# A change to a kernel

A Trainium2 kernel in Tile for eight cores. Each change is traced through the code before it is run; then its result is given, and at the end why.

## The inputs

From the reference program:

~~~python
D_MODEL = 1024
BATCH = 1
SEQ = 2048
DEPTH = 1
MIX_WIDTH = D_MODEL
ATT_WIDTH = MIX_WIDTH // 2
POOL_WIDTH = MIX_WIDTH - ATT_WIDTH
HEAD_DIM = 64
N_Q_HEADS = ATT_WIDTH // HEAD_DIM
N_KV_HEADS = 2
Q_PER_KV = N_Q_HEADS // N_KV_HEADS
KV_WIDTH = N_KV_HEADS * HEAD_DIM
Q_BLOCK = 128
GRID_W = 64
AXIS_ROPE_DIM = HEAD_DIM // 2
ROPE_THETA = 10000.0
POOL_WINDOWS = (2, 4, 8, 16)
N_POOL_GROUPS = len(POOL_WINDOWS)
POOL_GROUP_DIM = POOL_WIDTH // N_POOL_GROUPS
IN_PROJ_WIDTH = ATT_WIDTH + 2 * KV_WIDTH + POOL_WIDTH
D_FF = 2816
CONV_W = 3
N_MOD = 6
EPS = 1e-6
kernel_name = "hybrid_gqa_pool_convffn_adaln_block"
_drawn_inputs = setup_float32
def setup_float32(seed: int = 0) -> dict:
    key = jax.random.key(0)
    ks = jax.random.split(key, 16)
    f32 = jnp.float32
    nrm = lambda k, shape, s: jax.random.normal(k, shape, f32) * s
    return {
        "x": nrm(ks[0], (BATCH, SEQ, D_MODEL), 1.0),
        "c": nrm(ks[1], (BATCH, D_MODEL), 1.0),
        "w_ada": nrm(ks[2], (DEPTH, D_MODEL, N_MOD * D_MODEL), 0.5 * D_MODEL ** -0.5),
        "b_ada": nrm(ks[3], (DEPTH, N_MOD * D_MODEL), 0.01),
        "norm1_g": 1.0 + nrm(ks[4], (DEPTH, D_MODEL), 0.02),
        "w_in": nrm(ks[5], (DEPTH, D_MODEL, IN_PROJ_WIDTH), D_MODEL ** -0.5),
        "q_norm_g": 1.0 + nrm(ks[6], (DEPTH, HEAD_DIM), 0.02),
        "k_norm_g": 1.0 + nrm(ks[7], (DEPTH, HEAD_DIM), 0.02),
        "w_pool": nrm(ks[8], (DEPTH, N_POOL_GROUPS, POOL_GROUP_DIM, POOL_GROUP_DIM), POOL_GROUP_DIM ** -0.5),
        "pool_scale": 1.0 + nrm(ks[9], (DEPTH, POOL_WIDTH), 0.1),
        "w_out": nrm(ks[10], (DEPTH, MIX_WIDTH, D_MODEL), MIX_WIDTH ** -0.5),
        "norm2_g": 1.0 + nrm(ks[11], (DEPTH, D_MODEL), 0.02),
        "w_up": nrm(ks[12], (DEPTH, D_MODEL, 2 * D_FF), D_MODEL ** -0.5),
        "conv_w": nrm(ks[13], (DEPTH, CONV_W, 2 * D_FF), CONV_W ** -0.5),
        "conv_b": nrm(ks[14], (DEPTH, 2 * D_FF), 0.01),
        "w_down": nrm(ks[15], (DEPTH, D_FF, D_MODEL), D_FF ** -0.5),
    }
def setup_float32(seed=0):
    import zlib
    import numpy as np
    out = dict(_drawn_inputs(seed))
    spreads = {}
    factors = {'b_ada': 5.252,
     'norm1_g': 8.0,
     'q_norm_g': 8.0,
     'k_norm_g': 8.0,
     'pool_scale': 2.97,
     'norm2_g': 8.0,
     'conv_b': 34.441}
    for name, (base, spread) in spreads.items():
        noise = np.random.default_rng([zlib.crc32(name.encode()), seed]).standard_normal(out[name].shape)
        drawn = base * np.exp(spread * noise) if base else spread * noise
        out[name] = __import__('jax').numpy.asarray(drawn.astype(out[name].dtype))
    for name, factor in factors.items():
        out[name] = (out[name] * factor).astype(out[name].dtype)
    return out
def setup_inputs():
    return {k: jnp.asarray(v).astype(jnp.bfloat16) for k, v in setup_float32(0).items()}
~~~

## The kernel

This version passes the check below. Parts that the changes do not touch are left out, as marked.

~~~python
import numpy as np
import concourse.bass as bass
from concourse import mybir
from concourse.libnrt import PhysicalAddress, get_dma_mask_from_physical, logical_to_physical_core_id
F32 = mybir.dt.float32
BF = mybir.dt.bfloat16
FH = mybir.dt.float16
ACT = mybir.ActivationFunctionType
ALU = mybir.AluOpType
AX = mybir.AxisListType
NC = 8
T = 2048
D = 1024
TL = T // NC
KC = D // 128
# ... lines 16 to 18 left out
GRP = [list(range(NC))]
WINS = (2, 4, 8, 16)
MA = 16
MSC = 128.0
# ... lines 23 to 25 left out
def _table():
# ... lines 27 to 34 left out
    tab = np.zeros((NC, 128, 464), np.float32)
    for r in range(NC):
        tab[r, :, 0:128] = np.eye(128)
        tab[r, :, 128:256] = rope[r * TL + order[0:128]]
        tab[r, :, 256:384] = rope[r * TL + order[128:256]]
        for i in range(8):
            tab[r, :, 384 + i] = 1.0 if r * TL - 8 + i >= 0 else 0.0
            tab[r, :, 392 + i] = 1.0 if r * TL + TL + i < T else 0.0
        for g, w in enumerate(WINS):
            for i in range(16):
                q = r * TL + (i if i < 8 else TL - 16 + i)
                lo, hi = max(q - w // 2, 0), min(q + w // 2 - 1, T - 1)
                tab[r, :, 400 + g * 16 + i] = w / (hi - lo + 1)
    return tab.reshape(NC * 128, 464)
def kernel(tc, ins, outs):
# ... lines 50 to 53 left out
    def after(inst, prev):
        tc.add_manual_dep(inst.ins, prev.ins.name, sync_dep, reason="order of loads")
        return inst
    with (
        tc.sbuf_pool(name="c", bufs=1) as cp,
        tc.sbuf_pool(name="xw", bufs=1, reuse_waits="tile") as xp,
        tc.sbuf_pool(name="uw", bufs=1, reuse_waits="tile") as up_,
    ):
        pid = nc.sync.partition_id()
        pid_a = nc.scalar.partition_id()
# ... lines 64 to 82 stand in the diff
        nc.sync.dma_start(out=wa[:, 0 : 2 * D], in_=ins["w_ada"][0, :, 0 : 2 * D])
        xt = [cp.tile([128, D], BF, name=f"xt{i}") for i in range(2)]
        xh = cp.tile([16, D], BF, name="xh")
        tab = cp.tile([128, 464], F32, name="tab")
        base = nc.sync.snap(pid * TL)
        nc.sync.dma_start(out=xt[0][0:64, :], in_=x[0, bass.ds(base, 64), :])
        nc.sync.dma_start(out=xt[0][64:128, :], in_=x[0, bass.ds(base + 192, 64), :])
        nc.sync.dma_start(out=xt[1][:, :], in_=x[0, bass.ds(base + 64, 128), :])
        nc.scalar.dma_start(out=tab[:], in_=tab_d[bass.ds(nc.scalar.snap(pid_a * 128), 128), :])
        hl = nc.scalar.snap((pid_a * TL + (T - 8)) % T)
        hr = nc.scalar.snap((pid_a * TL + TL) % T)
# ... lines 94 to 98 left out
        r1 = cp.tile([68, 128], BF, name="r1")
        r2 = cp.tile([128, 128], BF, name="r2")
        r3 = cp.tile([48, 128], BF, name="r3")
        gqk = cp.tile([128, 2, 64], BF, name="gqk")
        cwr = ins["conv_w"][0].flatten().rearrange("(a b) -> a b", b=128)
        rows = lambda a: a.rearrange("(a b) -> a b", b=128)
        nc.gpsimd.dma_start(out=r1[0:48, :], in_=rows(ins["b_ada"][0, :]))
        nc.gpsimd.dma_start(out=r1[48:56, :], in_=rows(ins["norm1_g"][0, :]))
        nc.gpsimd.dma_start(out=r1[56:64, :], in_=rows(ins["norm2_g"][0, :]))
        nc.gpsimd.dma_start(out=r1[64:68, :], in_=rows(ins["pool_scale"][0, :]))
        nc.gpsimd.dma_start(out=gqk[:, 1, :], in_=ins["k_norm_g"][0:1, :].to_broadcast([128, 64]))
        nc.gpsimd.dma_start(out=gqk[:, 0, :], in_=ins["q_norm_g"][0:1, :].to_broadcast([128, 64]))
        wi = xp.tile([128, KC, 1280], BF, name="wi", offset=12288)
        wiv = ins["w_in"][0].rearrange("(k p) n -> p k n", p=128)
        nc.sync.dma_start(out=wi[:, :, 512:768], in_=wiv[:, :, 512:768])
        idh = cp.tile([128, 128], FH, name="idh")
# ... lines 115 to 122 stand in the diff
        nc.scalar.activation(ce[:], c_sb[:], ACT.Exp, scale=-1.0)
        nc.vector.tensor_scalar(ce[:], ce[:], 1e38, 1.0, ALU.min, ALU.add)
        cr = cp.tile([128, 1], F32, name="cr")
        nc.vector.reciprocal(cr[:], ce[:])
        ca = cp.tile([128, 1], FH, name="ca")
        nc.vector.tensor_mul(ca[:], c_sb[:], cr[:])
        mods = cp.tile([128, 48], F32, name="mods")
        ptl = cp.tile([128, 48], F32, name="ptl")
        pta = [cp.tile([128, NC, 16], F32, name="pta0"), cp.tile([128, NC, 32], F32, name="pta1")]
        def ada(i):
            lo, hi = ((0, 16), (16, 48))[i]
            ps = psV("ada")
            for t in range(lo, hi):
                nc.tensor.matmul(ps[:, t : t + 1], lhsT=wa[:, t * 128 : (t + 1) * 128], rhs=ca[:], start=True, stop=True)
            nc.vector.tensor_copy(ptl[:, lo:hi], ps[:, lo:hi])
# ... lines 138 to 141 left out
            nc.vector.tensor_reduce(mods[:, lo:hi], pta[i][:].rearrange("p r t -> p t r"), AX.X, ALU.add)
            nc.vector.tensor_add(mods[:, lo:hi], mods[:, lo:hi], cols[:, lo:hi])
            return trig
        cols = cp.tile([128, 68], F32, name="cols")
        cwc = cp.tile([128, 176], F32, name="cwc")
        pst = psT("rt", BF)
# ... lines 148 to 150 left out
        for o in (0, 256):
            after(nc.sync.dma_start(out=wi[:, :, o : o + 256], in_=wiv[:, :, o : o + 256]), trig)
        after(nc.sync.dma_start(out=wa[:, 2 * D : 6 * D], in_=ins["w_ada"][0, :, 2 * D : 6 * D]), trig)
        for o in (768, 1024):
            after(nc.sync.dma_start(out=wi[:, :, o : o + 256], in_=wiv[:, :, o : o + 256]), trig)
        wpl = cp.tile([128, 4, 128], BF, name="wpl")
        after(nc.sync.dma_start(out=wpl[:], in_=ins["w_pool"][0].rearrange("g c d -> c g d")), trig)
        n1, n2 = cols[:, 48:56], cols[:, 56:64]
        psc, cvb = cols[:, 64:68], cwc[:, 132:176]
# ... lines 160 to 175 stand in the diff
                nc.scalar.activation(sq[0:p], xx[0:p, :], ACT.Square, scale=1.0 / 32, accum_out=ms[0:p])
                r = rstd_of(ms[0:p], f"n1_{i}", 1, p)
# ... lines 178 to 187 stand in the diff
                    nc.scalar.activation(o, s, ACT.Identity, scale=a1[:, k : k + 1], bias=b1[:, k : k + 1])
            rg = cp.tile([128, 2, 2, 2, 64], F32, name="rg")
            gf = cp.tile([128, 2, 64], F32, name="gf")
            nc.gpsimd.tensor_copy(gf[:, 1, :], gqk[:, 1, :])
            nc.gpsimd.tensor_scalar(gf[:, 0, :], gqk[:, 0, :], 0.125, 0.0, ALU.mult, ALU.add)
            for z in (1, 0):
                for t in range(2):
                    nc.gpsimd.tensor_mul(rg[:, t, z, 0, :], rope[:, t, 0:64], gf[:, z, :])
                    sv = rope[:, t, 64:128].rearrange("p (a b i) -> p a b i", a=2, b=2)
                    gv = gf[:, z, :].rearrange("p (a b i) -> p a b i", a=2, b=2)
# ... lines 198 to 212 stand in the diff
                nc.vector.tensor_mul(t1v, pv, rg[:, t, z, 0, :].unsqueeze(1).to_broadcast([128, nh, 64]))
                p5 = ps.rearrange("p (h a b i) -> p h a b i", a=2, b=2, i=16)
                o5 = t2.rearrange("p (h a b i) -> p h a b i", a=2, b=2, i=16)
                s5 = rg[:, t, z, 1, :].rearrange("p (a b i) -> p a b i", a=2, b=2)
                for b in range(2):
                    nc.vector.tensor_mul(
                        o5[:, :, :, b, :], p5[:, :, :, 1 - b, :],
                        s5[:, :, b, :].unsqueeze(1).to_broadcast([128, nh, 2, 16]),
                    )
                nc.vector.tensor_add(t1, t1, t2)
            def mean_sq(ps, nh, name):
                sq = ep.tile([128, 512], F32, name="rsq", bufs=1, tag="rsq")
                nc.scalar.activation(sq[:, 0 : nh * 64], ps, ACT.Square, scale=0.125)
                ss = ep.tile([128, nh], F32, name=name)
                nc.vector.tensor_reduce(ss[:], sq[:, 0 : nh * 64].rearrange("p (h d) -> p h d", d=64), AX.X, ALU.add)
                return rstd_of(ss[:], name + "r", nh)
            kvp = [psA(f"kv{t}") for t in range(2)]
            for t in range(2):
                for k in range(KC):
                    nc.tensor.matmul(kvp[t][:, 0:256], lhsT=hT[:, k, t * 128 : (t + 1) * 128], rhs=wi[:, k, 512:768], start=k == 0, stop=k == KC - 1)
            kr = ep.tile([128, 2, 128], FH, name="kr")
# ... lines 234 to 240 stand in the diff
            kss = ep.tile([128, 4], F32, name="kss")
            nc.vector.tensor_reduce(kss[:], ksq[:].rearrange("p t (h d) -> p (t h) d", d=64), AX.X, ALU.add)
            kr_ = rstd_of(kss[:], "kss_r", 4)
            for t in range(2):
                nc.scalar.copy(mva[:, t, :, 0:64], kvp[t][:, 128:256].rearrange("p (g d) -> p g d", g=2))
            nc.vector.tensor_mul(
                kr[:].rearrange("p t (h d) -> p (t h) d", d=64), kt1[:].rearrange("p t (h d) -> p (t h) d", d=64),
                kr_[:].unsqueeze(2).to_broadcast([128, 4, 64]),
            )
            for t in range(2):
                nc.tensor.transpose(pt[:, t * 128 : (t + 1) * 128], kr[:, t, :], idh[:])
            nc.vector.tensor_copy(mk[:], pt[:, 0:256])
            with tc.collective(replica_groups=GRP, shared_outs=[KA[:], VA[:]], sems=2) as cc:
                i1 = cc.remote_dma_broadcast_einops(KA[0:64, :, 0, :], mk[0:64, :], remote_sem=cc.sems[0], repeat="R p f -> S p R f")
                i1 += cc.remote_dma_broadcast_einops(KA[64:128, :, 1, :], mk[64:128, :], remote_sem=cc.sems[0], repeat="R p f -> S p R f")
                i2 = cc.remote_dma_broadcast_einops(VA[:], mva[:].rearrange("p t g d -> p (t g d)"), remote_sem=cc.sems[1], repeat="R p f -> S p R f")
                cc.wait_inc(cc.sems[0], i1, acquire=[KA[:]])
                cc.wait_inc(cc.sems[1], i2, acquire=[VA[:]])
            trig = ada(1)
            chain = [trig] * 3
            def load(o, i):
# ... lines 262 to 271 stand in the diff
                    nc.tensor.matmul(ps[:], lhsT=hT[:, k, t * 128 : (t + 1) * 128], rhs=wi[:, k, 0:512], start=k == 0, stop=k == KC - 1)
                r = mean_sq(ps[:], 8, f"q{t}")
                t1 = ep.tile([128, 512], F32, name="rt1", bufs=1, tag="rt1")
                t2 = ep.tile([128, 512], F32, name="rt2", bufs=1, tag="rt2")
                rope_of(ps[:], 8, t, 0, t1[:], t2[:])
                nc.vector.tensor_mul(
# ... lines 278 to 284 stand in the diff
                nc.scalar.copy(qA[t][0:64, :, 0, :], ptv[0:64])
                nc.vector.tensor_copy(qA[t][64:128, :, 1, :], ptv[64:128])
            q_proj(0)
            hv = psh[:].rearrange("p (k c) -> p k c", k=KC)[:, :, 0:16]
            ht = ep.tile([128, KC, 16], F32, name="ht")
# ... lines 290 to 302 stand in the diff
                    mxs[u] = ep.tile([128, 2, 4], F32, name="mx", bufs=2, tag="mx")
# ... lines 304 to 338 stand in the diff
                pvv = pv[:, 0:130].rearrange("p (g d) -> p g d", g=2)
                rs = ep.tile([128, 2], F32, name="rs", bufs=2, tag="rs")
                nc.vector.reciprocal(rs[:], pvv[:, :, 64])
                nc.vector.tensor_mul(
                    att[t][:].rearrange("p (g j) d -> p g j d", g=2)[:, :, j, :], pvv[:, :, 0:64],
                    rs[:].unsqueeze(2).to_broadcast([128, 2, 64]),
                )
            up = up_.tile([128, 4, 272], F32, name="up", offset=57344)
            pooled = up_.tile([128, 4, TL], BF, name="pooled", offset=61696)
            catT = [ep.tile([128, KC, 128], BF, name=f"catT{t}") for t in range(2)]
            ends = lambda a: a.rearrange("p (a b) -> p a b", b=64)[:, 0:4:3, :]
            def pool_group(g):
                ps = psB("pool")
                for k in range(KC):
                    nc.tensor.matmul(ps[:, 0:272], lhsT=wi[:, k, 768 + g * 128 : 896 + g * 128], rhs=hT[:, k, :], start=k == 0, stop=k == KC - 1)
                u = up[:, g, :]
                nc.scalar.copy(ends(u[:, 8:264]), ps[:, 0:128].rearrange("p (a b) -> p a b", b=64))
                nc.scalar.copy(u[:, 72:200], ps[:, 128:256])
                nc.scalar.copy(u.rearrange("p (a b) -> p a b", b=8)[:, 0:34:33, :], ps[:, 256:272].rearrange("p (a b) -> p a b", b=8))
            wss = [up_.tile([128, 272], F32, name=f"ws{i}", offset=53504 + i * 1088) for i in range(3)]
            def pool_sums(g):
                u = up[:, g, :]
                ue = u.rearrange("p (a b) -> p a b", b=8)[:, 0:34:33, :]
                nc.gpsimd.tensor_mul(ue, ue, edge[:, 0:16].rearrange("p (a b) -> p a b", b=8))
                w = WINS[g]
                s, n, h = u, 272, 1
                while h < w:
                    d = wss[[1, 2, 4, 8].index(h) % 3]
                    nc.gpsimd.tensor_add(d[:, 0 : n - h], s[:, 0 : n - h], s[:, h:n])
                    s, n, h = d, n - h, h * 2
                o = 8 - w // 2
                eg = edge[:, 16 + g * 16 : 32 + g * 16]
                nc.gpsimd.tensor_mul(s[:, o : o + 8], s[:, o : o + 8], eg[:, 0:8])
                nc.gpsimd.tensor_mul(s[:, o + 248 : o + 256], s[:, o + 248 : o + 256], eg[:, 8:16])
                nc.gpsimd.tensor_scalar(s[:, o : o + 256], s[:, o : o + 256], 1.0 / w, 0.0, ALU.mult, ALU.add)
                nc.gpsimd.tensor_sub(pooled[:, g, :], s[:, o : o + 256], u[:, 8:264])
            def pool_mix(g):
                ps2 = psT("pmix", F32)
                nc.tensor.matmul(ps2[:, 0:256], lhsT=wpl[:, g, :], rhs=pooled[:, g, :], start=True, stop=True)
# ... lines 378 to 390 stand in the diff
                load(wo[:, k : k + 2, :], wov[:, k : k + 2, :])
            wuv = ins["w_up"][0].rearrange("(k p) (z n) -> p k z n", p=128, z=2)
            wua = [up_.tile([128, KC, 2, 256], BF, name=f"wua{i}", offset=i * 8192) for i in range(MA // 2)]
            for i in range(MA // 2):
                for z in range(2):
                    load(wua[i][:, :, z, :], wuv[:, :, z, i * 256 : (i + 1) * 256])
            wdv = ins["w_down"][0].rearrange("(k p) n -> p k n", p=128)
# ... lines 398 to 406 stand in the diff
                nc.tensor.transpose(pc[:, 128:176], r3[:, :], idb[0:48, 0:48])
                nc.scalar.copy(cwc[:], pc[:, 0:176])
            a2 = ep.tile([128, 8], F32, name="a2")
# ... lines 410 to 434 stand in the diff
                pt = psT("attT", BF)
                for i, k in enumerate(ks):
                    nc.tensor.transpose(pt[:, i * 128 : (i + 1) * 128], af[:, k * 128 : (k + 1) * 128], idb[:])
                for i, k in enumerate(ks):
                    nc.scalar.copy(catT[t][:, k, :], pt[:, i * 128 : (i + 1) * 128])
            def mix_part(t, n, ps, ks, first, last):
                for k in ks:
                    nc.tensor.matmul(ps[:], lhsT=catT[t][:, k, :], rhs=wo[:, k, n * 512 : (n + 1) * 512], start=first and k == ks[0], stop=last and k == ks[-1])
            def residual(t, n, ps, eng):
# ... lines 444 to 472 stand in the diff
                    elif k >= 4:
                        nc.scalar.activation(h2T[:, k, 65:193], s, ACT.Identity, scale=a2[:, k : k + 1], bias=b2[:, k : k + 1])
                    else:
                        nc.vector.tensor_scalar(h2T[:, k, 65:193], s, a2[:, k : k + 1], b2[:, k : k + 1], ALU.mult, ALU.add)
            def halo():
                nc.vector.tensor_copy(hm[:, 0:8], h2T[:, :, 1])
                nc.vector.tensor_copy(hm[:, 8:16], h2T[:, :, 256])
# ... lines 480 to 533 stand in the diff
            for z in range(2):
                nc.sync.dma_start(out=wub[:, :, z, :], in_=wuv[:, :, z, MA * 128 :])
            wd1 = xp.tile([128, 6, D], BF, name="wd1", offset=32768)
            nc.sync.dma_start(out=wd1[:], in_=wdv[:, 16:22, :])
            wds = [wd0[:, k, :] for k in range(16)] + [wd1[:, k, :] for k in range(6)]
            aT = lp.tile([128, MF, TL], BF, name="aT")
            for m in range(MF):
                pss = [p2.tile([128, 512], F32, name="u", tag="u", bufs=8) for _ in range(2)]
                res = []
                for z, f in enumerate((m, MF + m)):
                    ps = pss[z]
                    for k in range(KC):
                        w = wua[m // 2][:, k, z, m % 2 * 128 : m % 2 * 128 + 128] if m < MA else wub[:, k, z, (m - MA) * 128 : (m - MA + 1) * 128]
                        nc.tensor.matmul(ps[:, 0:258], lhsT=w, rhs=h2T[:, k, :], start=k == 0, stop=k == KC - 1)
                    t0 = lp.tile([128, TL], F32, name="t0", tag="t0", bufs=2)
                    cw = lambda i: cwc[:, i * 44 + f : i * 44 + f + 1]
                    nc.scalar.activation(t0[:], ps[:, 1:257], ACT.Identity, scale=cw(1), bias=cvb[:, f : f + 1])
                    nc.vector.scalar_tensor_tensor(t0[:], ps[:, 0:256], cw(0), t0[:], ALU.mult, ALU.add)
                    t2 = lp.tile([128, TL], F32 if z == 0 else BF, name="t2", tag=f"t2{z}", bufs=3)
                    nc.vector.scalar_tensor_tensor(t2[:], ps[:, 2:258], cw(2), t0[:], ALU.mult, ALU.add)
                    res.append(t2)
                sg = lp.tile([128, TL], BF, name="sg", tag="sg", bufs=3)
# ... lines 556 to 559 left out
            evs = [up_.tile([128, NC, w], BF, name=f"ev{i}", offset=i * 8192) for i, (t, c0, w) in enumerate(pieces)]
            ov = out[0].rearrange("(r s) d -> s r d", s=TL)
            with tc.collective(replica_groups=GRP, shared_outs=[e[:] for e in evs], sems=len(pieces)) as cc:
                for i, (t, c0, w) in enumerate(pieces):
                    ps = p2.tile([128, 512], F32, name="dn", tag="u", bufs=8)
                    for k in range(MF):
                        nc.tensor.matmul(ps[:, 0:w], lhsT=aT[:, k, t * 128 : (t + 1) * 128], rhs=wds[k][:, c0 : c0 + w], start=k == 0, stop=k == MF - 1)
                    sl = slice(c0, c0 + w)
                    to = lp.tile([128, 512], F32, name="to", bufs=2, tag="to")
                    nc.vector.tensor_mul(to[:, 0:w], ps[:, 0:w], g2b[:, sl])
                    ob = lp.tile([128, w], BF, name=f"ob{i}")
                    nc.vector.tensor_add(ob[:], to[:, 0:w], x1[t][:, sl])
                    ev = evs[i]
                    for arm in tc.SwitchCoreId([mybir.EngineType.Pool, mybir.EngineType.SP], n=128):
                        rank = arm.logical % NC
# ... lines 575 to 581 left out
                        else:
                            inc = sum(
                                bin(get_dma_mask_from_physical(logical_to_physical_core_id(arm.logical + r, arm.node_id_4), root)).count("1")
                                for r in range(1, NC)
# ... lines 586 to 589 left out
                            for p0, p1, s0 in sp:
                                nc.sync.dma_start(out=ov[s0 : s0 + p1 - p0, 0, sl], in_=ob[p0:p1, :])
                                nc.sync.dma_start(out=ov[s0 : s0 + p1 - p0, 1:NC, sl], in_=ev[p0:p1, 1:NC, :])
~~~

## The check

Each version is built for the chip and then run in the instruction-level simulator with its race detector on. The run must end, and the outputs must be finite and agree with the reference within bounds. A version can fail by a data race, a semaphore race, a deadlock, NaN or inf, wrong values, a read of memory that it has not written, or a refusal by the build. The simulator fills memory that was never written with NaN and refuses most reads of bytes that still belong to an earlier tile. Tile gives a tile its slot at its first write; tiles of one tag take their slots in the order in which the code first writes them, while other ready work may be reordered; a deadlock over slots is found when the kernel is built.

## Change 1, to the kernel above

~~~diff
--- before.py
+++ after.py
@@ -64,19 +64,37 @@
         pid_v = nc.vector.partition_id()
         pp_cm = tc.psum_pool(name="ps", bufs=1)
         pp = pp_cm.__enter__()
-        def psA(name="a", dt=F32):
-            return pp.tile([128, 512 if dt == F32 else 1024], dt, name=name, tag="a", bufs=2)
-        def psB(name="b", dt=F32):
-            return pp.tile([128, 1024 if dt == F32 else 2048], dt, name=name, tag="b", bufs=2)
-        def psV(name="v", dt=F32):
-            return pp.tile([128, 512 if dt == F32 else 1024], dt, name=name, tag="v", bufs=1)
-        def psT(name="t", dt=FH):
-            return pp.tile([128, 512 if dt == F32 else 1024], dt, name=name, tag="t", bufs=1)
+        ep_cm = tc.sbuf_pool(name="early", bufs=1)
+        ep = ep_cm.__enter__()
+        def bank(tag, bufs):
+            return lambda name=tag, dt=F32: pp.tile([128, 512 if dt == F32 else 1024], dt, name=name, tag=tag, bufs=bufs)
+        psA, psB, psV, psT = bank("a", 3), bank("b", 2), bank("v", 2), bank("t", 1)
+        mk = ep.tile([128, TL], FH, name="mk")
+        mva = ep.tile([128, 2, 2, 65], BF, name="mva")
+        KA = xp.tile([128, NC, 2, TL], FH, name="KA", offset=32768)
+        VA = ep.tile([128, NC, 260], BF, name="VA")
+        qA = [ep.tile([128, 4, 2, 128], FH, name=f"qA{t}") for t in range(2)]
+        zt = [ep.tile([128, 128], FH, name=f"z{i}") for i in range(2)]
+        hx = cp.tile([128, 10, 16], BF, name="hx")
+        mhalf = cp.tile([128, 8], F32, name="mhalf")
+        def constants():
+            nc.vector.memset(mhalf[:], -0.5)
+            nc.vector.memset(mva[:], 1.0)
+            for t in range(2):
+                nc.vector.memset(qA[t][64:128, :, 0, :], 0.0)
+                nc.vector.memset(qA[t][0:64, :, 1, :], 0.0)
+                nc.vector.memset(zt[t][:], 0.0)
+                nc.vector.memset(hx[:, 9 * t, :], 0.0)
+            nc.vector.memset(KA[64:128, :, 0, :], 0.0)
+            nc.vector.memset(KA[0:64, :, 1, :], 0.0)
+            nc.vector.memset(KA[64:65, :, 0, :], MSC)
+            nc.vector.memset(KA[0:1, :, 1, :], MSC)
         x = ins["x"]
         one = cp.tile([128, 1], F32, name="one")
         nc.vector.memset(one[:], 1.0)
         warm = cp.tile([128, 1], F32, name="warm")
         nc.scalar.activation(warm[:], one[:], ACT.Exp)
+        constants()
         c_sb = cp.tile([128, 1], BF, name="c_sb")
         nc.sync.dma_start(out=c_sb[:], in_=ins["c"][:, :].rearrange("o p -> p o"))
         wa = xp.tile([128, 6 * D], BF, name="wa", offset=0)
@@ -115,8 +133,6 @@
         nc.vector.tensor_copy(idh[:], idf)
         idb = cp.tile([128, 128], BF, name="idb")
         nc.vector.tensor_copy(idb[:], idf)
-        mhalf = cp.tile([128, 8], F32, name="mhalf")
-        nc.gpsimd.memset(mhalf[:], -0.5)
         sel = cp.tile([8, 8, 128], FH, name="sel")
         nc.vector.tensor_copy(sel[:], idf[0:8, 0:8].unsqueeze(2).to_broadcast([8, 8, 128]))
         ce = cp.tile([128, 1], F32, name="ce")
@@ -160,16 +176,15 @@
         a1 = cp.tile([128, 8], F32, name="a1")
         nc.vector.scalar_tensor_tensor(a1[:], mods[:, 8:16], 1.0, n1, ALU.add, ALU.mult)
         b1 = mods[:, 0:8]
-        with tc.sbuf_pool(name="early", bufs=1) as ep:
+        if True:
             def rstd_of(ms, name, w=1, parts=128):
                 r = ep.tile([128, w], F32, name=name)
                 nc.vector.tensor_scalar(r[0:parts], ms, EPS, None, ALU.add)
                 nc.gpsimd.tensor_tensor(r[0:parts], r[0:parts], mhalf[0:parts, 0:w], ALU.pow)
                 return r
             hT = up_.tile([128, KC, 272], FH, name="hT", offset=49152)
-            psx = psB("xT", FH)
-            psh = psA("xTh", FH)
-            xv = psx[:].rearrange("p (k c) -> p k c", k=KC)
+            psx = [psB(f"xT{i}", FH)[:].rearrange("p (k c) -> p k c", k=4) for i in range(2)]
+            psh = psV("xTh", FH)
             for i, (xx, p) in enumerate(((xt[0], 128), (xt[1], 128), (xh, 16))):
                 ms = ep.tile([128, 1], F32, name=f"ms{i}")
                 sq = ep.tile([128, D], BF, name="sq", bufs=1, tag="sq")
@@ -178,10 +193,10 @@
                 xn = ep.tile([128, D], FH, name="xn", bufs=2, tag="xn")
                 nc.vector.tensor_scalar(xn[0:p], xx[0:p, :], r[0:p], None, ALU.mult)
                 for k in range(KC):
-                    o = xv[:, k, i * 128 : (i + 1) * 128] if i < 2 else psh[:, k * 128 : k * 128 + p]
+                    o = psx[k // 4][:, k % 4, i * 128 : (i + 1) * 128] if i < 2 else psh[:, k * 128 : k * 128 + p]
                     nc.tensor.transpose(o, xn[0:p, k * 128 : (k + 1) * 128], idh[0:p, 0:p])
             for k in range(KC):
-                o, s = hT[:, k, 0:256], xv[:, k, :]
+                o, s = hT[:, k, 0:256], psx[k // 4][:, k % 4, :]
                 if k < 4:
                     nc.vector.tensor_scalar(o, s, a1[:, k : k + 1], b1[:, k : k + 1], ALU.mult, ALU.add)
                 else:
@@ -198,15 +213,6 @@
                     ov = rg[:, t, z, 1, :].rearrange("p (a b i) -> p a b i", a=2, b=2)
                     for b in range(2):
                         nc.gpsimd.tensor_mul(ov[:, :, b, :], sv[:, :, b, :], gv[:, :, 1 - b, :])
-            mk = ep.tile([128, TL], FH, name="mk")
-            mva = ep.tile([128, 2, 2, 65], BF, name="mva")
-            nc.gpsimd.memset(mva[:], 1.0)
-            KA = xp.tile([128, NC, 2, TL], FH, name="KA", offset=32768)
-            VA = ep.tile([128, NC, 260], BF, name="VA")
-            nc.gpsimd.memset(KA[64:128, :, 0, :], 0.0)
-            nc.gpsimd.memset(KA[0:64, :, 1, :], 0.0)
-            nc.gpsimd.memset(KA[64:65, :, 0, :], MSC)
-            nc.gpsimd.memset(KA[0:1, :, 1, :], MSC)
             def rope_of(ps, nh, t, z, t1, t2):
                 pv = ps.rearrange("p (h d) -> p h d", d=64)
                 t1v = t1.rearrange("p (h d) -> p h d", d=64)
@@ -234,7 +240,7 @@
             kt1 = ep.tile([128, 2, 128], F32, name="kt1")
             kt2 = ep.tile([128, 2, 128], F32, name="kt2")
             ksq = ep.tile([128, 2, 128], F32, name="ksq")
-            pt = psT("kT")
+            pt = psT("kT", FH)
             for t in range(2):
                 nc.scalar.activation(ksq[:, t, :], kvp[t][:, 0:128], ACT.Square, scale=0.125)
                 rope_of(kvp[t][:, 0:128], 2, t, 1, kt1[:, t, :], kt2[:, t, :])
@@ -262,10 +268,6 @@
                 d = after(nc.sync.dma_start(out=o, in_=i), chain[-3])
                 chain.append(d)
             qp = [ep.tile([128, 512], FH, name=f"qp{t}") for t in range(2)]
-            qA = [ep.tile([128, 4, 2, 128], FH, name=f"qA{t}") for t in range(2)]
-            for t in range(2):
-                nc.gpsimd.memset(qA[t][64:128, :, 0, :], 0.0)
-                nc.gpsimd.memset(qA[t][0:64, :, 1, :], 0.0)
             def q_proj(t):
                 ps = psA("q")
                 for k in range(KC):
@@ -278,7 +280,7 @@
                     qp[t][:].rearrange("p (j g d) -> p j g d", g=2, d=64), t1[:].rearrange("p (g j d) -> p j g d", g=2, d=64),
                     r[:].rearrange("p (g j) -> p j g", g=2).unsqueeze(3).to_broadcast([128, 4, 2, 64]),
                 )
-                pt = psT("qT")
+                pt = psT("qT", FH)
                 for j in range(4):
                     nc.tensor.transpose(pt[:, j * 128 : (j + 1) * 128], qp[t][:, j * 128 : (j + 1) * 128], idh[:])
                 ptv = pt[:, 0:512].rearrange("p (j c) -> p j c", j=4)
@@ -290,13 +292,11 @@
             nc.vector.tensor_mul(ht[:], hv, a1[:].unsqueeze(2).to_broadcast([128, KC, 16]))
             nc.vector.tensor_add(hT[:, :, 256:272], ht[:], b1.unsqueeze(2).to_broadcast([128, KC, 16]))
             q_proj(1)
-            zt = [ep.tile([128, 128], FH, name=f"z{i}") for i in range(2)]
-            for i in range(2):
-                nc.gpsimd.memset(zt[i][:], 0.0)
             att = [ep.tile([128, 8, 64], BF, name=f"att{t}") for t in range(2)]
             units = [(t, j) for t in range(2) for j in range(4)]
             mxs = {}
-            def scores(u, ci):
+            def scores(c):
+                u, ci = divmod(c, 8)
                 t, j = units[u]
                 ch, g = ci // 2, ci % 2
                 if ci == 0:
@@ -304,35 +304,35 @@
                 ps = psA("s")
                 nc.tensor.matmul(ps[:], lhsT=qA[t][:, j, g, :], rhs=KA[:, 2 * ch : 2 * ch + 2, g, :], start=True, stop=True)
                 nc.vector.tensor_reduce(mxs[u][:, 1 - g, ch : ch + 1], ps[:], AX.X, ALU.max)
+            def row_max(u):
+                m2 = ep.tile([128, 2], F32, name="m2", bufs=2, tag="m2")
+                nc.vector.tensor_reduce(m2[:], mxs[u][:], AX.X, ALU.max)
+                nc.vector.tensor_scalar(zt[u % 2][:].rearrange("p (a b) -> p a b", a=2)[:, :, 0], m2[:], -1.0 / MSC, None, ALU.mult)
             def max_rows(u):
                 t, j = units[u]
-                m2 = ep.tile([128, 2], F32, name="m2", bufs=2, tag="m2")
-                nc.vector.tensor_reduce(m2[:], mxs[u][:], AX.X, ALU.max)
-                zz = zt[u % 2]
-                nc.vector.tensor_scalar(zz[:].rearrange("p (a b) -> p a b", a=2)[:, :, 0], m2[:], -1.0 / MSC, None, ALU.mult)
-                pz = psT("zT")
-                nc.tensor.transpose(pz[:, 0:128], zz[:], idh[:])
+                pz = psT("zT", FH)
+                nc.tensor.transpose(pz[:, 0:128], zt[u % 2][:], idh[:])
                 nc.scalar.copy(qA[t][64:128, j, 0, :], pz[64:128, 0:128])
                 nc.scalar.copy(qA[t][0:64, j, 1, :], pz[0:64, 0:128])
-            def probs(u, q):
+            def probs(u, kp):
                 t, j = units[u]
                 st = psB("st")
-                for i in range(8):
-                    kp, kk, g = 2 * q + i // 4, i // 2 % 2, i % 2
+                for i in range(4):
+                    kk, g = i // 2, i % 2
                     nc.tensor.matmul(
                         st[:, i * 128 : (i + 1) * 128], lhsT=KA[:, kp, g, kk * 128 : (kk + 1) * 128], rhs=qA[t][:, j, g, :],
                         start=True, stop=True,
                     )
-                pe = ep.tile([128, 1024], BF, name="pe", tag="pe", bufs=3)
+                pe = ep.tile([128, 512], BF, name="pe", tag="pe", bufs=4)
                 nc.scalar.activation(pe[:], st[:], ACT.Exp)
                 return pe
-            def values(u, q, pe, pv):
-                for i in range(8):
-                    kp, kk, g = 2 * q + i // 4, i // 2 % 2, i % 2
+            def values(kp, pe, pv):
+                for i in range(4):
+                    kk, g = i // 2, i % 2
                     nc.tensor.matmul(
                         pv[:, g * 65 : g * 65 + 65], lhsT=pe[:, i * 128 : (i + 1) * 128],
                         rhs=VA[:, kp, kk * 130 + g * 65 : kk * 130 + g * 65 + 65],
-                        start=q == 0 and i == 0, stop=q == 3 and i >= 6, skip_group_check=True,
+                        start=kp == 0 and i == 0, stop=kp == 7 and i >= 2, skip_group_check=True,
                     )
             def normalise(u, pv):
                 t, j = units[u]
@@ -378,13 +378,9 @@
                 sc = psc[:, g : g + 1]
                 nc.scalar.mul(catT[0][:, 4 + g, :].rearrange("p (a b) -> p a b", b=64), ends(ps2[:, 0:256]), sc)
                 nc.scalar.mul(catT[1][:, 4 + g, :], ps2[:, 64:192], sc)
-            for g in range(4):
-                pool_group(g)
-            for ci in range(8):
-                scores(0, ci)
-            max_rows(0)
-            for g in range(4):
-                pool_sums(g)
+            load(r2[:, :], cwr[0:128, :])
+            load(r3[0:4, :], cwr[128:132, :])
+            load(r3[4:48, :], rows(ins["conv_b"][0, :]))
             wo = cp.tile([128, KC, D], BF, name="wo")
             wov = ins["w_out"][0].rearrange("(k p) n -> p k n", p=128)
             for k in range(0, KC, 2):
@@ -398,9 +394,6 @@
             wd0 = xp.tile([128, 16, D], BF, name="wd0", offset=0)
             for k in range(0, 16, 4):
                 load(wd0[:, k : k + 4, :], wdv[:, k : k + 4, :])
-            nc.gpsimd.dma_start(out=r2[:, :], in_=cwr[0:128, :])
-            nc.gpsimd.dma_start(out=r3[0:4, :], in_=cwr[128:132, :])
-            nc.gpsimd.dma_start(out=r3[4:48, :], in_=rows(ins["conv_b"][0, :]))
             def conv_cols():
                 pc = psT("ct", BF)
                 nc.tensor.transpose(pc[:, 0:128], r2[:, :], idb[:])
@@ -410,25 +403,22 @@
             b2 = mods[:, 24:32]
             gb = [ep.tile([128, D], FH, name="g1bc"), cp.tile([128, D], FH, name="g2bc")]
             g1b, g2b = gb
+            gc = [ep.tile([128, 8], FH, name=f"gc{i}") for i in range(2)]
+            gr = [ep.tile([8, 128], FH, name=f"gr{i}") for i in range(2)]
             def gates():
                 nc.vector.scalar_tensor_tensor(a2[:], mods[:, 32:40], 1.0, n2, ALU.add, ALU.mult)
                 for i, o in ((0, 16), (1, 40)):
-                    gc = ep.tile([128, 8], FH, name=f"gc{i}")
-                    nc.gpsimd.tensor_copy(gc[:], mods[:, o : o + 8])
-                    pg = psT("gT")
-                    nc.tensor.transpose(pg[0:8, 0:128], gc[:], idh[:])
-                    gr = ep.tile([8, 128], FH, name=f"gr{i}")
-                    nc.scalar.copy(gr[:], pg[0:8, 0:128])
-                    for n in range(2):
-                        ps = psT("gbc", F32)
-                        for k in range(4):
-                            nc.tensor.matmul(ps[:, k * 128 : (k + 1) * 128], lhsT=sel[:, n * 4 + k, :], rhs=gr[:], start=True, stop=True)
-                        nc.scalar.copy(gb[i][:, n * 512 : (n + 1) * 512], ps[:])
+                    nc.vector.tensor_copy(gc[i][:], mods[:, o : o + 8])
+                    pg = psT("gT", FH)
+                    nc.tensor.transpose(pg[0:8, 0:128], gc[i][:], idh[:])
+                    nc.scalar.copy(gr[i][:], pg[0:8, 0:128])
+            def gate_bc(i, n):
+                ps = psT("gbc", F32)
+                for k in range(4):
+                    nc.tensor.matmul(ps[:, k * 128 : (k + 1) * 128], lhsT=sel[:, n * 4 + k, :], rhs=gr[i][:], start=True, stop=True)
+                nc.scalar.copy(gb[i][:, n * 512 : (n + 1) * 512], ps[:])
             x1 = [cp.tile([128, D], F32, name=f"x1_{t}") for t in range(2)]
             h2T = cp.tile([128, KC, 258], BF, name="h2T")
-            hx = cp.tile([128, 10, 16], BF, name="hx")
-            nc.gpsimd.memset(hx[:, 0, :], 0.0)
-            nc.gpsimd.memset(hx[:, 9, :], 0.0)
             hm = ep.tile([128, 16], BF, name="hm")
             def att_cols(t, ks):
                 af = att[t][:].rearrange("p h d -> p (h d)")
@@ -444,29 +434,39 @@
                 sl = slice(n * 512, (n + 1) * 512)
                 nc.vector.tensor_mul(x1[t][:, sl], ps[:], g1b[:, sl])
                 eng.tensor_add(x1[t][:, sl], x1[t][:, sl], xt[t][:, sl])
-            def norm2(t):
+            n2r = {}
+            def norm2_stat(t):
                 ss = ep.tile([128, 2], F32, name=f"s2_{t}")
                 sq = ep.tile([128, D], BF, name="sq", bufs=1, tag="sq")
                 for n in range(2):
                     sl = slice(n * 512, (n + 1) * 512)
                     nc.scalar.activation(sq[:, sl], x1[t][:, sl], ACT.Square, scale=1.0 / 32, accum_out=ss[:, n : n + 1])
+                n2r[t] = ss
+            def norm2_rstd(t):
+                ss = n2r[t]
                 s1 = ep.tile([128, 1], F32, name=f"s3_{t}")
-                nc.gpsimd.tensor_add(s1[:], ss[:, 0:1], ss[:, 1:2])
-                r = rstd_of(s1[:], f"n2_{t}")
+                nc.vector.tensor_add(s1[:], ss[:, 0:1], ss[:, 1:2])
+                n2r[t] = rstd_of(s1[:], f"n2_{t}")
+            def norm2_xn(t):
                 xn = ep.tile([128, D], FH, name="xn", bufs=2, tag="xn")
                 for n in range(2):
                     sl = slice(n * 512, (n + 1) * 512)
                     if n == 0 or t == 0:
-                        nc.vector.tensor_scalar(xn[:, sl], x1[t][:, sl], r[:], None, ALU.mult)
+                        nc.vector.tensor_scalar(xn[:, sl], x1[t][:, sl], n2r[t][:], None, ALU.mult)
                     else:
-                        nc.scalar.mul(xn[:, sl], x1[t][:, sl], r[:])
-                pts = [psT("h2T"), psV("h2T", FH) if t == 1 else None]
+                        nc.scalar.mul(xn[:, sl], x1[t][:, sl], n2r[t][:])
+                n2r[t] = xn
+            def norm2_T(t):
+                xn = n2r[t]
+                pts = [psT("h2T", FH), psV("h2T", FH) if t == 1 else None]
                 pts[1] = pts[1] or pts[0]
                 hk = lambda k: pts[k // 4][:, k * 128 : (k + 1) * 128]
                 for k in range(KC):
                     nc.tensor.transpose(hk(k), xn[:, k * 128 : (k + 1) * 128], idh[:])
-                for k in range(KC):
-                    s = hk(k)
+                n2r[t] = hk
+            def norm2_out(t, ks):
+                for k in ks:
+                    s = n2r[t](k)
                     if t == 0:
                         o = h2T[:, k, 1:257].rearrange("p (a b) -> p a b", b=64)[:, 0:4:3, :]
                         nc.scalar.activation(o, s.rearrange("p (a b) -> p a b", b=64), ACT.Identity, scale=a2[:, k : k + 1], bias=b2[:, k : k + 1])
@@ -480,54 +480,81 @@
                 with tc.collective(replica_groups=GRP, shared_outs=[hx[:]], sems=1) as cc:
                     inc = cc.remote_dma_broadcast_einops(hx[:, 1:9, :], hm[:], remote_sem=cc.sems[0], repeat="R p f -> S p R f")
                     cc.wait_inc(cc.sems[0], inc, acquire=[hx[:]])
+            def halo_in():
                 nc.vector.tensor_copy(h2T[:, :, 0], hx[:, bass.ds(pid_v, 1), 8:16].rearrange("p o k -> p (o k)"))
                 nc.vector.tensor_copy(h2T[:, :, 257], hx[:, bass.ds(pid_v + 2, 1), 0:8].rearrange("p o k -> p (o k)"))
-            def side(u, q):
-                if u == 0 and q >= 2:
-                    for g in ((0, 1) if q == 2 else (2, 3)):
-                        pool_mix(g)
-                if u == 1 and q == 0:
-                    gates()
-                if u == 2 and q == 0:
-                    conv_cols()
-                if u == 4 and q == 1:
-                    att_cols(0, (0, 1, 2, 3))
-                if u == 4 and q in (2, 3):
-                    n = q - 2
-                    ps = psA("mix")
-                    mix_part(0, n, ps, (4, 5, 6, 7, 0, 1, 2, 3), True, True)
-                    residual(0, n, ps, nc.gpsimd)
-                if u == 5 and q == 1:
-                    norm2(0)
-                if u == 5 and q == 3:
-                    halo()
-                if u == 6 and q == 1:
-                    att_cols(1, (0, 2))
-            mix = []
-            for u in range(8):
-                pv = psV("pv")
-                prev = None
-                for q in range(4):
-                    if u + 1 < 8:
-                        scores(u + 1, 2 * q)
-                        scores(u + 1, 2 * q + 1)
-                    pe = probs(u, q)
-                    if prev is not None:
-                        values(u, q - 1, prev, pv)
-                    prev = pe
-                    side(u, q)
-                    if u == 7 and q < 2:
-                        mix.append(psA("mix"))
-                        mix_part(1, q, mix[q], (4, 5, 6, 7, 0, 2), True, False)
-                values(u, 3, prev, pv)
-                if u + 1 < 8:
-                    max_rows(u + 1)
-                normalise(u, pv)
-            att_cols(1, (1, 3))
+            mix = {}
+            plan = {}
+            def at(slot, f, *args):
+                plan.setdefault(slot, []).append((f, args))
+            def mix_start(t, n):
+                mix[t, n] = psA("mix")
+            for g in range(4):
+                at(10 + 2 * g, pool_mix, g)
+            at(19, conv_cols)
+            at(20, gates)
+            for i in range(4):
+                at(23 + 2 * i, gate_bc, i // 2, i % 2)
+            at(36, att_cols, 0, (0, 1, 2, 3))
             for n in range(2):
-                mix_part(1, n, mix[n], (1, 3), False, True)
-                residual(1, n, mix[n], nc.vector)
-            norm2(1)
+                at(38 + 5 * n, mix_start, 0, n)
+                for i, ks in enumerate(((4, 5), (6, 7), (0, 1), (2, 3))):
+                    at(38 + 5 * n + i, lambda n, ks, i: mix_part(0, n, mix[0, n], ks, i == 0, i == 3), n, ks, i)
+                at(42 + 5 * n, lambda n: residual(0, n, mix[0, n], nc.gpsimd), n)
+            at(51, norm2_stat, 0)
+            at(53, norm2_rstd, 0)
+            at(55, norm2_xn, 0)
+            at(56, norm2_T, 0)
+            for i in range(4):
+                at(56 + i, norm2_out, 0, (2 * i, 2 * i + 1))
+            at(60, halo)
+            at(61, att_cols, 1, (0, 2))
+            for n in range(2):
+                at(62, mix_start, 1, n)
+                for i, ks in enumerate(((4, 5), (6, 7), (0, 2))):
+                    at(62 + i, lambda n, ks, i: mix_part(1, n, mix[1, n], ks, i == 0, False), n, ks, i)
+            with tc.manual_schedule(engines={mybir.EngineType.PE, mybir.EngineType.Activation, mybir.EngineType.DVE}):
+                for g in range(4):
+                    pool_group(g)
+                    scores(2 * g)
+                    scores(2 * g + 1)
+                    pool_sums(g)
+                row_max(0)
+                scores(8)
+                scores(9)
+                max_rows(0)
+                scores(10)
+                pes, pvs = {}, {}
+                for s in range(67):
+                    u, kp = divmod(s, 8)
+                    if s + 11 < 64:
+                        scores(s + 11)
+                    if kp == 5 and u + 1 < 8:
+                        row_max(u + 1)
+                    if kp == 6 and u + 1 < 8:
+                        max_rows(u + 1)
+                    if s < 64:
+                        pes[s] = probs(u, kp)
+                    if 2 <= s < 66:
+                        u2, kp2 = divmod(s - 2, 8)
+                        if kp2 == 0:
+                            pvs[u2] = psV("pv")
+                        values(kp2, pes.pop(s - 2), pvs[u2])
+                    if s >= 10 and kp == 2:
+                        normalise(u - 1, pvs.pop(u - 1))
+                    for f, args in plan.get(s, ()):
+                        f(*args)
+                att_cols(1, (1, 3))
+                for n in range(2):
+                    mix_part(1, n, mix[1, n], (1, 3), False, True)
+                    residual(1, n, mix[1, n], nc.vector)
+                norm2_stat(1)
+                norm2_rstd(1)
+                norm2_xn(1)
+                norm2_T(1)
+                norm2_out(1, range(KC))
+                halo_in()
+        ep_cm.__exit__(None, None, None)
         pp_cm.__exit__(None, None, None)
         with tc.sbuf_pool(name="late", bufs=1, reuse_waits="tile") as lp, tc.psum_pool(name="ps2", bufs=1, reuse_waits="tile") as p2:
             wub = lp.tile([128, KC, 2, (MF - MA) * 128], BF, name="wub")
~~~

### Trace

1. Hunks in order.
   - PSUM helpers become `bank(tag, bufs)`: tags a 3, b 2, v 2, t 1. Default dtype is F32.
   - `ep` opens earlier. `mk, mva, KA, VA, qA, zt, hx, mhalf` move up, and the memsets among them move to `constants()` on `nc.vector`.
   - `psx` splits over two b tiles; `psh` moves to tag v.
   - `scores(c)`, `row_max`, `max_rows`, 4-block `probs`/`values`; `pe` is 512 wide with 4 buffers.
   - The r2/r3, wo, wua and wd0 loads now stand in the code before `pool_group`/`pool_sums`.
   - `gates`, `gate_bc` and norm2 are split; `halo_in` is separate.
   - A `plan` by slot runs under `tc.manual_schedule` for PE, Activation and DVE.

2. PSUM size. A tile is 512 F32 or 1024 two-byte elements, 2 KiB, one bank. 3+2+2+1 = 8 banks, which is what the Trainium skill's PSUM page gives per partition. `ps[:, 0:272]` for the pool, 4·128 = 512 for `st` and 4·256 = 1024 fp16 for each `psx` all fit.

3. Default dtype. `psT` used to default to FH. The transposes now pass FH: "kT", "qT", "zT", "gT", "h2T". "rt", "ct" and "attT" pass BF; "pmix" and "gbc" pass F32. Each transpose output matches its input dtype.

4. Who writes the moved constants? `mva` is set to 1.0 before `nc.scalar.copy(mva[:, t, :, 0:64]...)`, so column 64 stays one. KA's zero rows 64:128 (g=0) and 0:64 (g=1) are written, then row 64 and row 0 get MSC; Tile orders the overlapping writes. Remote writes fill `KA[0:64, :, 0, :]` and `KA[64:128, :, 1, :]`, disjoint from the memsets. `hx` rows 0 and 9 are memset and rows 1:9 arrive remotely. Partition starts are 0 or 64, and all targets are SBUF.

5. xp offsets for the earlier KA write: wa 0..12288, wi 12288..32768 (8·1280·2 = 20480), KA 32768..40960 (8·2·256·2 = 8192). An early KA memset overlaps neither load.

6. Tag v: ada(0), xTh, ada(1), then pv0... xTh is read by `ht` before the loop. pv0 is first written at s=2, pv1 at s=10, and `normalise(0)` comes at s=10. pv2 at s=18 finds pv0's slot free. Last, `values` for 63 is at s=65 and `normalise(7)` at s=66 (u=8, kp=2), inside `range(67)`. `norm2_T(1)` then takes v.

7. Scores against maxima. Before the loop 0..7, `row_max(0)`, 8, 9, `max_rows(0)`, 10; at s=0 score 11. Unit u's last score 8u+7 is issued at s=8u-4 (kp 4), `row_max(u)` at kp 5, `max_rows(u)` at kp 6, `probs(u,0)` at s=8u. So the scores read qA's extra row as zero and probs reads the negative maximum. For u=7: score 63 at s=52, 53, 54, 56. `mx` with 2 buffers: unit u+1 first writes at kp 5 of u-1, when u-1's maximum was reduced eight slots earlier.

8. Could tag a lock under fixed PE order? `mix[0,0]` is first written at s=38 and freed by `residual` at s=42. Scores 50, 51 and 52 pass at s=39..41 through the other two slots, each freed by its DVE reduction. Strict rotation would send score 52 to the mix bank before mix_part's last matmul, but the rule states order of first write, and slots come from free ones, so score 52 takes score 50's slot. `mix[0,1]` spans 43..47 the same way. At s=62 two mix tiles open, but scores stopped at s=52.

9. Tag t has one bank. `norm2_T(0)` at 56 holds it until `norm2_out` at 59. The other t users are 54 and 46 (`max_rows`) and 61 (`att_cols`); none falls in 56..59. At s=14 `max_rows(2)` precedes `pool_mix(2)`, each evacuated directly. conv_cols 19, gates 20, gate_bc 23, 25, 27, 29, max_rows 22 and 30 and att_cols 36 do not interleave.

10. `values` accumulation. One `start` at kp=0, i=0 clears the bank's bits. i=1 writes columns 65:130 with bits clear and overwrites; i=2, 3 add. This is the first of the idioms the Trainium skill's PSUM page says work for two groups in one bank. `stop` at kp=7, i≥2 covers both g. `pes.pop(s-2)`: three pe tiles are live of 4; st has 2.

11. Plan data order. `att_cols(0)` at 36 follows `normalise(3)` at 34. `att_cols(1,(0,2))` at 61 needs units 4 and 5, normalised at 42 and 50. Columns 1 and 3 come after s=66. Residual 0 at 42/47 follows gate_bc 23/25; norm2_stat(0) at 51, rstd 53, xn 55. The lambdas receive n, ks and i as arguments. `halo` at 60 reads h2T columns 1 and 256, which `norm2_out(0)` writes through `0:4:3` (1..64, 193..256). `halo_in` follows the acquire.

12. Moved loads. wd0 (0..32768) is now written in the code before `pool_group` reads `wi`. Does it overwrite wi? wi's release depends on all its accessors, so wd0 waits. wua[6] (49152..57344) overlaps hT and ws; wua[7] (57344..65536) overlaps up and pooled. Here up is first written after that load in code, so a lock would arise if wua[7] took the place first. Each load waits for `chain[-3]`, and the chain starts at ada(1)'s trigger. wua[7] z=0 follows three row loads, four of wo and fourteen of wua, roughly 0.5 MiB each, over 20 µs. `pool_group(0)` directly follows q_proj(1) on PE, and its first ACT copy claims up.

13. The rest of that overlap. wua[6] is held off by hT until `pool_group(3)`; ws0 and ws1 are taken at `pool_sums(0)`/(1) and held through `pool_sums(3)`, and ws2 is taken in `pool_sums(2)`. So ws is in place before wua[6] can enter. pooled is written in `pool_sums(0)`, while up still holds wua[7] off. DMA timing supports this order; no printed line forces it, so some risk stays.

14. Weighing. Slots, indices, bank sharing and first writers close. The riskiest new access is the wua[7] load standing before up's first write, closed by the `chain[-3]` wait and the release over all accessors. A slot deadlock at build is the remaining failure; the forecast is a pass.

Verdict before the run: it passes the check (chance of passing: 70 in 100).

### Result

The version deadlocked.

~~~text
concourse.bass_interp.DeadlockException: Deadlock detected!
Tile wd1_1781 (needed by I-1782, InstDMACopy from kernel.py::564) is waiting for a slot of tag 'offset=32768 bytes=12288 bufs=1 align_bytes=32' of pool 'xw' (bufs=1); live tiles on the bytes of that tag's free slots: KA_117.
Tile pool_566 (needed by I-567, InstMatmult from kernel.py::353) is waiting for a slot of tag 'b' of pool 'ps' (bufs=2); all of that tag's slots are held by pool_516, pool_541.
Tile wua6_480 (needed by I-494, InstDMACopy from kernel.py::268) is waiting for a slot of tag 'offset=49152 bytes=8192 bufs=1 align_bytes=32' of pool 'uw' (bufs=1); live tiles on the bytes of that tag's free slots: hT_225.
Tile up_459 (needed by I-525, InstTensorCopy from kernel.py::355) is waiting for a slot of tag 'offset=57344 bytes=4352 bufs=1 align_bytes=32' of pool 'uw' (bufs=1); live tiles on the bytes of that tag's free slots: wua7_481.
Tile wd0_498 (needed by I-500, InstDMACopy from kernel.py::268) is waiting for a slot of tag 'offset=0 bytes=32768 bufs=1 align_bytes=32' of pool 'xw' (bufs=1); live tiles on the bytes of that tag's free slots: wi_167.
If the tiles on a line above must be live at the same time, raise bufs= for their tag or give some of them another tag.
If tiles on the same bytes must be live at the same time, give one of them other bytes, for example with offset= or a larger ring window.
Core 0, ins I-497, InstDMACopy from kernel.py::268 deadlocked waiting for instruction I-494, InstDMACopy from kernel.py::268 to complete in instruction I-497
Core 0, ins I-499, InstDMACopy from kernel.py::268 deadlocked waiting for instruction I-495, InstDMACopy from kernel.py::268 to complete in instruction I-499
Core 0, ins I-526, InstTensorCopy from kernel.py::356 deadlocked waiting for instruction I-525, InstTensorCopy from kernel.py::355 to start in instruction I-526
[cut]
~~~

## Trying a fix

The message, cut at its end, has up_459, first written by I-525 in pool_group, waiting for wua7_481 on bytes 57344 to 61696. Step 12 named this overlap but expected arrival time to settle it. Tile keeps overlapping first writes in program order: up, now later in code, must wait for wua7's last use, the FFN matmuls behind pool_group. Unfreed pool_516 and pool_541 then block pool_566; hT_225 and wi_167 stay live, holding wua6_480 and wd0_498. Moving pool_group and pool_sums below the load loops set this off. The same slip affects pooled (61696) against wua7, and ws0 to ws2 (53504 to 56768) against wua6. This repair puts all these first writes before the wua loads while keeping the planned interleaving; issuing the loads directly after the four pool_sums does both.

~~~diff
--- before.py
+++ after.py
@@ -388,11 +388,12 @@
             wuv = ins["w_up"][0].rearrange("(k p) (z n) -> p k z n", p=128, z=2)
             wua = [up_.tile([128, KC, 2, 256], BF, name=f"wua{i}", offset=i * 8192) for i in range(MA // 2)]
-            for i in range(MA // 2):
-                for z in range(2):
-                    load(wua[i][:, :, z, :], wuv[:, :, z, i * 256 : (i + 1) * 256])
+            def load_ffn():
+                for i in range(MA // 2):
+                    for z in range(2):
+                        load(wua[i][:, :, z, :], wuv[:, :, z, i * 256 : (i + 1) * 256])
+                for k in range(0, 16, 4):
+                    load(wd0[:, k : k + 4, :], wdv[:, k : k + 4, :])
             wdv = ins["w_down"][0].rearrange("(k p) n -> p k n", p=128)
             wd0 = xp.tile([128, 16, D], BF, name="wd0", offset=0)
-            for k in range(0, 16, 4):
-                load(wd0[:, k : k + 4, :], wdv[:, k : k + 4, :])
             def conv_cols():
                 pc = psT("ct", BF)
@@ -520,4 +521,5 @@
                     scores(2 * g + 1)
                     pool_sums(g)
+                load_ffn()
                 row_max(0)
                 scores(8)
~~~

up, pooled, all three ws tiles and every reader of hT and wi now precede the FFN loads in the code. wua6 waits for pool_sums(3), and wua7 for pool_mix(3) at slot 16, neither of which needs those weights. Byte counts and the load chain are unchanged. The loads now sit inside manual_schedule, but on the sync engine, which it does not list. A slot or ordering fault later in the new plan, hidden so far, is the main risk; a pass is likelier. Chance of passing: 80 in 100.

The patched version passed the check.

The pass confirms that the build orders the slots once the short-lived tiles come first; the patched version was not run on a chip. It cures the fault and keeps the planned interleaving. It gives up only the early code place of the `wua` and `wd0` loads. The `wd0` move was not tested alone and the message did not demand it: for its place `wd0` waited only for `wi`'s readers in `pool_group`.

## Why change 1 failed

Of tiles placed by offset that overlap, Tile keeps the first writes in program order, and each waits for the last use of the tiles written earlier on its bytes; this is settled from the tools' source. Before the change the four `pool_group` and four `pool_sums` calls stood above the load loops, so `up`, `pooled` and the `ws` tiles came first on those bytes and the weights waited for them.

On a chip. The build stops while the instructions are being ordered, so no program exists and nothing reaches a chip.

The trace in hindsight. Step 12 went wrong. It saw that "a lock would arise if wua[7] took the place first" and closed it with transfer times: "roughly 0.5 MiB each, over 20 µs". Time cannot decide it, because the order of first writes in the code does.

Its "its first ACT copy claims up" is false for the same reason. The fourteen `wua` loads do stand before that load in the code, but it does not have to wait for all of them. `chain[-3]` only ties a load to the load three places back, and the first load into `wua7` has the second load into `wua5` there, so it does not wait for `wua6`. Only the second load into `wua7` waits for a load into `wua6`.

The release of `wi` over all accessors in step 12 and the hold by `hT` in step 13 are real, but neither keeps `wua7` off `up`'s bytes. Step 13's "ws is in place before wua[6] can enter" and "while up still holds wua[7] off" fail by the same rule, and its "DMA timing supports this order" is no ground. Step 14 repeats the error when it calls the access "closed by the `chain[-3]` wait and the release over all accessors". Step 8 was not contradicted by the message, and the patched version, which keeps that plan, passed.

To carry over. When a change swaps the code order of the first writes of tiles with fixed offsets on the same bytes, check that no use of the tile now written first depends on work that needs the other tile. An estimated transfer time cannot stand in for that check.
